# Look-ahead depth of the software-pipelined loop in the first RMSNorm-and-transpose phase

A Trainium2 kernel in raw Bass, reviewed for correctness before it was run.

## The reference

~~~python
import jax, jax.numpy as jnp
from jax import lax
import numpy as np
D_MODEL = 1024
BATCH = 1
SEQ = 2048
DEPTH = 2
CHUNK = 64
N_MIXERS = 2
EPS = 1e-6
RET_HEADS = 4
RET_DK = D_MODEL // RET_HEADS
RET_DV = 2 * RET_DK
RET_QK_DIM = RET_HEADS * RET_DK
RET_V_DIM = RET_HEADS * RET_DV
RET_IN_DIM = 2 * RET_QK_DIM + 2 * RET_V_DIM
ROPE_BASE = 10000.0
POOL_WINDOWS = (2, 4, 8, 16)
POOL_GROUPS = len(POOL_WINDOWS)
POOL_GROUP_DIM = D_MODEL // POOL_GROUPS
MOE_GROUPS = 4
MOE_EXPERTS_PER_GROUP = 8
MOE_EXPERTS = MOE_GROUPS * MOE_EXPERTS_PER_GROUP
MOE_TOP_K = 2
MOE_D_FF = 256
MOE_BLOCK_ROWS = 128
kernel_name = "hybrid_retention_pool_hier_moe"
def rmsnorm(x, gain):
    xf = x.astype(jnp.float32)
    inv = lax.rsqrt(jnp.mean(xf * xf, axis=-1, keepdims=True) + EPS)
    return (xf * inv * gain.astype(jnp.float32)).astype(x.dtype)
def rope(x, pos):
    half = x.shape[-1] // 2
    inv_freq = 1.0 / (ROPE_BASE ** (jnp.arange(half, dtype=jnp.float32) / half))
    ang = pos[:, None] * inv_freq[None, :]
    cos = jnp.cos(ang)[None, :, None, :]
    sin = jnp.sin(ang)[None, :, None, :]
    x1, x2 = x[..., :half], x[..., half:]
    return jnp.concatenate([x1 * cos - x2 * sin, x1 * sin + x2 * cos], axis=-1)
def chunk_retention(q, k, v):
    B, H, S, dk = q.shape
    dv = v.shape[-1]
    n_chunks = S // CHUNK
    log_g = jnp.log(1.0 - jnp.exp2(-5.0 - jnp.arange(H, dtype=jnp.float32)))[:, None]
    j = jnp.arange(CHUNK, dtype=jnp.float32)
    intra_decay = jnp.exp(log_g[:, :, None] * jnp.abs(j[:, None] - j[None, :]))
    q_dec = jnp.exp(log_g * (j + 1.0))[None, :, :, None]
    k_dec = jnp.exp(log_g * (CHUNK - 1.0 - j))[None, :, :, None]
    chunk_dec = jnp.exp(log_g * CHUNK)[None, :, :, None]
    qc = q.reshape(B, H, n_chunks, CHUNK, dk)
    kc = k.reshape(B, H, n_chunks, CHUNK, dk)
    vc = v.reshape(B, H, n_chunks, CHUNK, dv)
    scores = jnp.einsum('bhncd,bhnmd->bhncm', qc, kc) * intra_decay[None, :, None]
    intra = jnp.einsum('bhncm,bhnme->bhnce', scores, vc)
    def step(state, inp):
        qn, kn, vn = inp
        cross = jnp.einsum('bhcd,bhde->bhce', qn * q_dec, state)
        state = state * chunk_dec + jnp.einsum('bhcd,bhce->bhde', kn * k_dec, vn)
        return state, cross
    xs = (jnp.moveaxis(qc, 2, 0), jnp.moveaxis(kc, 2, 0), jnp.moveaxis(vc, 2, 0))
    state0 = jnp.zeros((B, H, dk, dv), jnp.float32)
    _, cross = lax.scan(step, state0, xs)
    out = intra + jnp.moveaxis(cross, 0, 2)
    return out.reshape(B, H, S, dv)
def retention_mixer(h, w_in, w_out):
    B, S, _ = h.shape
    proj = h @ w_in
    q = proj[..., :RET_QK_DIM].astype(jnp.float32).reshape(B, S, RET_HEADS, RET_DK)
    k = proj[..., RET_QK_DIM:2 * RET_QK_DIM].astype(jnp.float32).reshape(B, S, RET_HEADS, RET_DK)
    v = proj[..., 2 * RET_QK_DIM:2 * RET_QK_DIM + RET_V_DIM].astype(jnp.float32).reshape(B, S, RET_HEADS, RET_DV)
    g = proj[..., 2 * RET_QK_DIM + RET_V_DIM:].astype(jnp.float32)
    pos = jnp.arange(S, dtype=jnp.float32)
    q = rope(q, pos)
    k = rope(k, pos) * (RET_DK ** -0.5)
    o = chunk_retention(q.transpose(0, 2, 1, 3), k.transpose(0, 2, 1, 3), v.transpose(0, 2, 1, 3))
    mu = jnp.mean(o, axis=-1, keepdims=True)
    var = jnp.mean(jnp.square(o - mu), axis=-1, keepdims=True)
    o = (o - mu) * lax.rsqrt(var + EPS)
    o = o.transpose(0, 2, 1, 3).reshape(B, S, RET_V_DIM)
    return (jax.nn.silu(g) * o).astype(h.dtype) @ w_out
def pool_mixer(h, w_group, scale):
    B, S, D = h.shape
    hg = h.astype(jnp.float32).reshape(B, S, POOL_GROUPS, POOL_GROUP_DIM)
    cs = jnp.concatenate([jnp.zeros((B, 1, POOL_GROUPS, POOL_GROUP_DIM), jnp.float32),
                          jnp.cumsum(hg, axis=1)], axis=1)
    t = jnp.arange(S)[:, None]
    win = jnp.array(POOL_WINDOWS, dtype=jnp.int32)[None, :]
    lo = jnp.maximum(t + 1 - win, 0)
    cnt = (t + 1 - lo).astype(jnp.float32)
    gidx = jnp.arange(POOL_GROUPS)[None, :]
    window_sum = cs[:, 1:] - cs[:, lo, gidx]
    pooled = window_sum / cnt[None, :, :, None] - hg
    y = jnp.einsum('bsgc,gcd->bsgd', pooled.astype(h.dtype), w_group).reshape(B, S, D)
    return y * scale
def hier_moe(h, w_group_router, b_group_router, w_expert_router, b_expert_router,
             w_gate, w_up, w_down):
    B, S, D = h.shape
    T = B * S
    xf = h.reshape(T, D)
    g_logits = (xf @ w_group_router).astype(jnp.float32) + b_group_router.astype(jnp.float32)
    g_prob = jax.nn.softmax(g_logits, axis=-1)
    grp = jnp.argmax(g_logits, axis=-1)
    g_gate = jnp.take_along_axis(g_prob, grp[:, None], axis=-1)
    e_logits = (xf @ w_expert_router).astype(jnp.float32).reshape(T, MOE_GROUPS, MOE_EXPERTS_PER_GROUP)
    e_logits = e_logits + b_expert_router.astype(jnp.float32)[None]
    e_sel = jnp.take_along_axis(e_logits, grp[:, None, None], axis=1)[:, 0]
    top_p, top_i = lax.top_k(jax.nn.softmax(e_sel, axis=-1), MOE_TOP_K)
    top_p = top_p / jnp.sum(top_p, axis=-1, keepdims=True)
    weights = g_gate * top_p
    expert = grp[:, None] * MOE_EXPERTS_PER_GROUP + top_i
    P = T * MOE_TOP_K
    n_blocks = -(-P // MOE_BLOCK_ROWS) + MOE_EXPERTS
    e_flat = expert.reshape(P)
    tok_flat = jnp.repeat(jnp.arange(T, dtype=jnp.int32), MOE_TOP_K)
    w_flat = weights.reshape(P)
    order = jnp.argsort(e_flat)
    e_s, tok_s, w_s = e_flat[order], tok_flat[order], w_flat[order]
    counts = jax.ops.segment_sum(jnp.ones((P,), jnp.int32), e_flat, num_segments=MOE_EXPERTS)
    starts = jnp.cumsum(counts) - counts
    padded = ((counts + MOE_BLOCK_ROWS - 1) // MOE_BLOCK_ROWS) * MOE_BLOCK_ROWS
    pad_ends = jnp.cumsum(padded)
    pad_starts = pad_ends - padded
    dest = pad_starts[e_s] + (jnp.arange(P, dtype=jnp.int32) - starts[e_s])
    buf_tok = jnp.full((n_blocks * MOE_BLOCK_ROWS,), T, jnp.int32).at[dest].set(tok_s)
    buf_w = jnp.zeros((n_blocks * MOE_BLOCK_ROWS,), jnp.float32).at[dest].set(w_s)
    blk_start = jnp.arange(n_blocks, dtype=jnp.int32) * MOE_BLOCK_ROWS
    blk_expert = jnp.minimum(jnp.searchsorted(pad_ends, blk_start, side='right'), MOE_EXPERTS - 1)
    x_pad = jnp.concatenate([xf, jnp.zeros((1, D), xf.dtype)], axis=0)
    def run_block(args):
        idx, e = args
        xb = x_pad[idx]
        hid = jax.nn.silu(xb @ w_gate[e]) * (xb @ w_up[e])
        return hid @ w_down[e]
    ys = lax.map(run_block, (buf_tok.reshape(n_blocks, MOE_BLOCK_ROWS), blk_expert))
    ys = ys * buf_w.reshape(n_blocks, MOE_BLOCK_ROWS, 1).astype(ys.dtype)
    out = jnp.zeros((T + 1, D), xf.dtype).at[buf_tok].add(ys.reshape(-1, D))[:T]
    return out.reshape(B, S, D)
def setup_inputs(seed: int = 0) -> dict:
    key = jax.random.key(seed)
    ks = jax.random.split(key, 16)
    n_ret = (DEPTH + N_MIXERS - 1) // N_MIXERS
    n_pool = DEPTH // N_MIXERS
    nrm = jax.random.normal
    x = nrm(ks[0], (BATCH, SEQ, D_MODEL), jnp.float32)
    norm_mix = 1.0 + 0.02 * nrm(ks[1], (DEPTH, D_MODEL), jnp.float32)
    norm_ffn = 1.0 + 0.02 * nrm(ks[2], (DEPTH, D_MODEL), jnp.float32)
    ret_w_in = nrm(ks[3], (n_ret, D_MODEL, RET_IN_DIM), jnp.float32) * D_MODEL ** -0.5
    ret_w_out = nrm(ks[4], (n_ret, RET_V_DIM, D_MODEL), jnp.float32) * RET_V_DIM ** -0.5
    pool_w = nrm(ks[5], (n_pool, POOL_GROUPS, POOL_GROUP_DIM, POOL_GROUP_DIM), jnp.float32) * POOL_GROUP_DIM ** -0.5
    pool_scale = 0.5 + 0.1 * nrm(ks[6], (n_pool, D_MODEL), jnp.float32)
    moe_w_group = nrm(ks[7], (DEPTH, D_MODEL, MOE_GROUPS), jnp.float32) * D_MODEL ** -0.5
    moe_b_group = 0.01 * nrm(ks[8], (DEPTH, MOE_GROUPS), jnp.float32)
    moe_w_expert = nrm(ks[9], (DEPTH, D_MODEL, MOE_EXPERTS), jnp.float32) * D_MODEL ** -0.5
    moe_b_expert = 0.01 * nrm(ks[10], (DEPTH, MOE_GROUPS, MOE_EXPERTS_PER_GROUP), jnp.float32)
    moe_w_gate = nrm(ks[11], (DEPTH, MOE_EXPERTS, D_MODEL, MOE_D_FF), jnp.float32) * D_MODEL ** -0.5
    moe_w_up = nrm(ks[12], (DEPTH, MOE_EXPERTS, D_MODEL, MOE_D_FF), jnp.float32) * D_MODEL ** -0.5
    moe_w_down = nrm(ks[13], (DEPTH, MOE_EXPERTS, MOE_D_FF, D_MODEL), jnp.float32) * MOE_D_FF ** -0.5
    final_norm = 1.0 + 0.02 * nrm(ks[14], (D_MODEL,), jnp.float32)
    return {"x": x, "norm_mix": norm_mix, "norm_ffn": norm_ffn,
            "ret_w_in": ret_w_in, "ret_w_out": ret_w_out,
            "pool_w": pool_w, "pool_scale": pool_scale,
            "moe_w_group": moe_w_group, "moe_b_group": moe_b_group,
            "moe_w_expert": moe_w_expert, "moe_b_expert": moe_b_expert,
            "moe_w_gate": moe_w_gate, "moe_w_up": moe_w_up, "moe_w_down": moe_w_down,
            "final_norm": final_norm}
def reference(x, norm_mix, norm_ffn, ret_w_in, ret_w_out, pool_w, pool_scale,
              moe_w_group, moe_b_group, moe_w_expert, moe_b_expert,
              moe_w_gate, moe_w_up, moe_w_down, final_norm):
    for layer in range(DEPTH):
        h = rmsnorm(x, norm_mix[layer])
        slot = layer // N_MIXERS
        if layer % N_MIXERS == 0:
            y = retention_mixer(h, ret_w_in[slot], ret_w_out[slot])
        else:
            y = pool_mixer(h, pool_w[slot], pool_scale[slot])
        x = x + y
        h = rmsnorm(x, norm_ffn[layer])
        x = x + hier_moe(h, moe_w_group[layer], moe_b_group[layer],
                         moe_w_expert[layer], moe_b_expert[layer],
                         moe_w_gate[layer], moe_w_up[layer], moe_w_down[layer])
    return rmsnorm(x, final_norm)
_drawn_inputs = setup_inputs
def setup_inputs(seed=0):
    import zlib
    import numpy as np
    out = dict(_drawn_inputs(seed))
    spreads = {}
    factors = {'moe_b_group': 3.237, 'moe_b_expert': 2.675, 'final_norm': 2.873}
    for name, (base, spread) in spreads.items():
        noise = np.random.default_rng([zlib.crc32(name.encode()), seed]).standard_normal(out[name].shape)
        drawn = base * np.exp(spread * noise) if base else spread * noise
        out[name] = __import__('jax').numpy.asarray(drawn.astype(out[name].dtype))
    for name, factor in factors.items():
        out[name] = (out[name] * factor).astype(out[name].dtype)
    return out
~~~

## The kernel before

This version passed the check below.

Parts that the change does not touch are left out, as marked.

~~~python
from contextlib import ExitStack
import numpy as np
import concourse.bass as bass
from concourse import mybir
F32 = mybir.dt.float32
F32R = mybir.dt.float32r
I32 = mybir.dt.int32
ALU = mybir.AluOpType
ACT = mybir.ActivationFunctionType
AX = mybir.AxisListType
P = 128
SEQ = 2048
D = 1024
DC = D // P
TILES = SEQ // P
EPS = 1e-6
HEADS = 4
DK = D // HEADS
DV = 2 * DK
VDIM = HEADS * DV
VC = VDIM // P
CHUNK = 64
ROPE_BASE = 10000.0
WINDOWS = (2, 4, 8, 16)
REACH = max(WINDOWS)
PG = len(WINDOWS)
PGD = D // PG
GROUPS = 4
PER_GROUP = 8
EXPERTS = GROUPS * PER_GROUP
TOPK = 2
FF = 256
FC = FF // P
ROUTES = GROUPS + EXPERTS
BLOCKS = SEQ * TOPK // P + EXPERTS
BIG = 1e30
def ds(start, size):
    return bass.ds(start, size)
def three_pass(pe, out, x_hi, x_lo, w_hi, w_lo, first, last):
    pe.matmul(out, x_hi, w_hi, start=first, stop=False)
    pe.matmul(out, x_hi, w_lo, start=False, stop=False)
    return pe.matmul(out, x_lo, w_hi, start=False, stop=last)
def skewed(eng, n, front, back, unroll):
    def step(t, slot, more=True):
        if more:
            front(t + 1, (slot + 1) % unroll)
        back(t, slot)
    front(0, 0)
    with eng.Fori(0, n // unroll - 1) as i:
        for slot in range(unroll):
            step(unroll * i + slot, slot)
    for slot in range(unroll):
        step(n - unroll + slot, slot, slot < unroll - 1)
def pairs(eng, n, step):
    with eng.Fori(0, n // 2) as i:
        step(2 * i, 0)
        step(2 * i + 1, 1)
class Scope:
    def __init__(self, nc, tag, past):
        self.nc, self.tag, self.ctx, self.ticks = nc, tag, ExitStack(), {}
        self.sems, self.past = [], past
    def __enter__(self):
        self.ctx.__enter__()
        return self
    def __exit__(self, *a):
        self.ctx.__exit__(*a)
        if self.past:
            for sem in self.past[-1].sems:
                self.nc.release_semaphore(sem)
        self.past.append(self)
    def clear_before(self, eng):
        for sem in self.past[-1].sems:
            eng.sem_clear(sem)
    def sb(self, name, shape, dt=F32):
        return self.ctx.enter_context(self.nc.sbuf_tensor(f"{self.tag}_{name}", shape, dt))
    def slots(self, name, n, shape, dt=F32):
        t = self.sb(name, [shape[0], n] + shape[1:], dt)
        return [t[:, i] for i in range(n)]
    def ps(self, name, shape, dt=F32):
        return self.ctx.enter_context(self.nc.psum_tensor(f"{self.tag}_{name}", shape, dt))
    def sem(self, name):
        self.sems.append(self.nc.alloc_semaphore(f"{self.tag}_{name}"))
        return self.sems[-1]
    def passed(self, eng):
        eng.sem_inc(self.ticks[eng.engine], 1)
    def block(self):
        for name in ("PE", "DVE", "Activation", "Pool", "SP"):
            self.ticks[mybir.EngineType[name]] = self.sem(f"passed_{name}")
        return self.ctx.enter_context(self.nc.Block())
def moe_phase(nc, past, tag, h, w_gate, w_up, w_down, y_rows, token_of_row, block_of_expert, ident):
    with Scope(nc, tag, past) as s:
        raw_gate = s.slots("raw_gate", 2, [P, DC, FF])
        raw_up = s.slots("raw_up", 2, [P, DC, FF])
        raw_down = s.slots("raw_down", 2, [P, FC, D])
        gu_hi = s.slots("gu_hi", 2, [P, DC, 2 * FF], F32R)
        gu_lo = s.slots("gu_lo", 2, [P, DC, 2 * FF], F32R)
        dn_hi = s.slots("dn_hi", 2, [P, FC, D], F32R)
        dn_lo = s.slots("dn_lo", 2, [P, FC, D], F32R)
        rows = s.sb("rows", [P, D])
        row_index = s.sb("row_index", [P, 1], I32)
        x_hi = s.sb("x_hi", [P, DC, P], F32R)
        x_lo = s.sb("x_lo", [P, DC, P], F32R)
        silu = s.sb("silu", [P, FC, P])
        hid = s.sb("hid", [P, FC, P])
        hT_hi = s.sb("hT_hi", [P, FC, P], F32R)
        hT_lo = s.sb("hT_lo", [P, FC, P], F32R)
        y = s.sb("y", [P, 2, D])
        ps_x = s.ps("ps_x", [P, DC, P])
        ps_gu = [s.ps(f"ps_gu{j}", [P, 4, P]) for j in range(FC)]
        ps_hT = [s.ps(f"ps_hT{j}", [P, 512]) for j in range(FC)]
        ps_y = s.ps("ps_y", [P, D])
        warm = s.sb("warm", [P, 1])
        ones_set = s.sem("ones_set")
        warmed = s.sem("warmed")
        gate_landed = [s.sem(f"gate_landed{i}") for i in range(2)]
        up_landed = [s.sem(f"up_landed{i}") for i in range(2)]
        down_landed = [s.sem(f"down_landed{i}") for i in range(2)]
        w_hi_ready = s.sem("w_hi_ready")
        gu_split = s.sem("gu_split")
        dn_split = s.sem("dn_split")
        index_ready = s.sem("index_ready")
        rows_landed = s.sem("rows_landed")
        xT_ready = s.sem("xT_ready")
        x_hi_ready = s.sem("x_hi_ready")
        x_split = s.sem("x_split")
        gu_ready = s.sem("gu_ready")
        silu_ready = s.sem("silu_ready")
        hid_ready = s.sem("hid_ready")
        hT_ready = s.sem("hT_ready")
        hT_hi_ready = s.sem("hT_hi_ready")
        hT_split = s.sem("hT_split")
        y_summed = s.sem("y_summed")
        y_left = s.sem("y_left")
        y_right = s.sem("y_right")
        y_stored = s.sem("y_stored")
        y_free = s.sem("y_free")
        CHUNKS = 6
        HI_ORDER = (4, 0, 5, 1, 2, 3)
        def chunk(buf, par, k):
            if k < 4:
                half, up = k // 2, k % 2
                c = slice(half * DC // 2, (half + 1) * DC // 2)
                if buf is None:
                    return (raw_up if up else raw_gate)[par][:, c, :]
                return buf[0][par][:, c, up * FF:(up + 1) * FF]
            if buf is None:
                return raw_down[par][:, k - 4, :]
            return buf[1][par][:, k - 4, :]
        HI, LO = (gu_hi, dn_hi), (gu_lo, dn_lo)
        landed = [gate_landed, up_landed, gate_landed, up_landed, down_landed, down_landed]
        def over_blocks(eng, e, first_step, step, ready=None):
            b0 = eng.value_load(block_of_expert[0:1, ds(e, 1)], min_val=0, max_val=BLOCKS - 1)
            b1 = eng.value_load(block_of_expert[0:1, ds(e + 1, 1)], min_val=1, max_val=BLOCKS)
            if ready:
                eng.wait_ge(*ready)
            first_step(b0)
            with eng.If(b1 > b0 + 1):
                with eng.Fori(b0 + 1, b1) as b:
                    step(b)
        def over_experts(eng, body):
            with eng.Fori(0, EXPERTS // 2 - 1) as i:
                body(2 * i, 0, True)
                body(2 * i + 1, 1, True)
            body(EXPERTS - 2, 0, True)
            body(EXPERTS - 1, 1, False)
        blk = s.block()
        @blk.sync
        def _(sp):
            def load(e, par, wait):
                if wait:
                    sp.wait_ge(gu_split, 4 * (e - 1))
                sp.dma_start(raw_gate[par][:, :, :], w_gate[e].rearrange("(c p) f -> p c f", p=P)
                             ).then_inc(gate_landed[par], 16)
                sp.dma_start(raw_up[par][:, :, :], w_up[e].rearrange("(c p) f -> p c f", p=P)
                             ).then_inc(up_landed[par], 16)
                if wait:
                    sp.wait_ge(dn_split, 2 * (e - 1))
                sp.dma_start(raw_down[par][:, :, :], w_down[e].rearrange("(c p) d -> p c d", p=P)
                             ).then_inc(down_landed[par], 16)
            load(0, 0, False)
            load(1, 1, False)
            with sp.Fori(1, EXPERTS // 2) as i:
                load(2 * i, 0, True)
                load(2 * i + 1, 1, True)
        @blk.gpsimd
        def _(pool):
            pool.memset(warm[:, :], 1.0).then_inc(ones_set, 1)
            s.clear_before(pool)
            def gather(b):
                if not (isinstance(b, int) and b == 0):
                    pool.wait_ge(xT_ready, 2 * b)
                pool.tensor_copy(row_index[:, :], token_of_row[:, ds(b, 1)]).then_inc(index_ready, 1)
                pool.wait_ge(index_ready, 1)
                pool.wait_ge(index_ready, b + 1)
                pool.indirect_dma_start(
                    out=rows[:, :], out_offset=None, in_=h[:, :],
                    in_offset=bass.IndirectOffsetOnAxis(ap=row_index[:, 0:1], axis=0),
                ).then_inc(rows_landed, 16)
            def split_down(e, par):
                for k in (4, 5):
                    pool.wait_ge(w_hi_ready, CHUNKS * e + HI_ORDER.index(k) + 1)
                    pool.tensor_tensor(chunk(LO, par, k), chunk(None, par, k),
                                       chunk(HI, par, k).bitcast(F32), ALU.subtract).then_inc(dn_split, 1)
            def step(b, fill=lambda: None):
                gather(b + 2)
                fill()
                pool.wait_ge(y_left, b + 1)
                pool.wait_ge(y_right, b + 1)
# ... lines 209 to 251 left out
                        pair = (e + 1) // 2 if isinstance(e, int) else (e + 1 - (1 - par)) // 2
                        block(b, lambda k: split_w(e + 1, pair, 1 - par, k))
                    else:
                        block(b, lambda k: None)
                over_blocks(act, e, first, lambda b: block(b, lambda k: None))
            act.wait_ge(ones_set, 1)
            act.activation(warm[:, :], warm[:, :], ACT.Silu).then_inc(warmed, 1)
            for k in HI_ORDER:
                split_w(0, 0, 0, k)
            for j in range(2):
                split_x(0, j)
            over_experts(act, expert)
        @blk.vector
        def _(dve):
            def split_w(e, par, k):
                dve.wait_ge(w_hi_ready, CHUNKS * e + HI_ORDER.index(k) + 1)
                dve.tensor_tensor(chunk(LO, par, k), chunk(None, par, k),
                                  chunk(HI, par, k).bitcast(F32), ALU.subtract).then_inc(gu_split, 1)
            def split_x(b, j):
                c = slice(4 * j, 4 * j + 4)
                dve.wait_ge(x_hi_ready, 2 * b + j + 1)
                dve.tensor_tensor(x_lo[:, c, :], ps_x[:, c, :], x_hi[:, c, :].bitcast(F32),
                                  ALU.subtract).then_inc(x_split, 1)
            def block(b, fill):
                for j in range(FC):
                    fill(j)
                    dve.wait_ge(silu_ready, 2 * b + j + 1)
                    dve.tensor_tensor(hid[:, j, :], silu[:, j, :], ps_gu[j][:, 1, :], ALU.mult).then_inc(hid_ready, 1)
                for j in range(FC):
                    dve.wait_ge(hT_hi_ready, 2 * b + j + 1)
                    dve.tensor_tensor(hT_lo[:, j, :], ps_hT[j][:, 0:P], hT_hi[:, j, :].bitcast(F32),
                                      ALU.subtract).then_inc(hT_split, 1)
                    split_x(b + 1, j)
                for k in range(2, 4):
                    fill(k)
                dve.wait_ge(y_summed, 2 * b + 2)
                dve.wait_ge(y_free, b + 1)
                s.passed(dve)
                dve.tensor_copy(y[:, ds(b % 2, 1), D // 2:D].rearrange("p a d -> p (a d)"), ps_y[:, D // 2:D]).then_inc(y_right, 1)
            def expert(e, par, more):
                if more:
                    first = lambda b: block(b, lambda k: split_w(e + 1, 1 - par, k))
                else:
                    first = lambda b: block(b, lambda k: None)
                over_blocks(dve, e, first, lambda b: block(b, lambda k: None))
            for k in range(4):
                split_w(0, 0, k)
            for j in range(2):
                split_x(0, j)
            over_experts(dve, expert)
        @blk.tensor
        def _(pe):
            def transpose_rows(b):
                pe.wait_ge(rows_landed, 16 * (b + 1))
                for j in range(2):
                    for c in range(4 * j, 4 * j + 4):
                        last = pe.transpose(ps_x[:, c, :], rows[:, c * P:(c + 1) * P], ident[:, :])
                    last.then_inc(xT_ready, 1)
            def block(e, par, b):
                pe.wait_ge(x_split, 2 * b + 2)
                for j in range(FC):
                    for c in range(DC):
                        units = [w[par][:, c, :].rearrange("p (a j n) -> p j a n", a=2, j=FC)[:, j]
                                 for w in (gu_hi, gu_lo)]
                        last = three_pass(pe, ps_gu[j][:, 0:2, :], x_hi[:, c, :], x_lo[:, c, :],
                                          *units, c == 0, c == DC - 1)
                    last.then_inc(gu_ready, 1)
                for j in range(FC):
                    pe.wait_ge(hid_ready, 2 * b + j + 1)
                    pe.transpose(ps_hT[j][:, 0:P], hid[:, j, :], ident[:, :]).then_inc(hT_ready, 1)
                    if j == 0:
                        transpose_rows(b + 1)
                pe.wait_ge(dn_split, 2 * (e + 1))
                pe.wait_ge(y_left, b)
                pe.wait_ge(y_right, b)
                for c in range(FC):
                    pe.wait_ge(hT_split, 2 * b + c + 1)
                    for n in range(2):
                        cols = slice(n * D // 2, (n + 1) * D // 2)
                        last = three_pass(pe, ps_y[:, cols], hT_hi[:, c, :], hT_lo[:, c, :],
                                          dn_hi[par][:, c, cols], dn_lo[par][:, c, cols], c == 0, c == FC - 1)
                        if c == FC - 1:
                            last.then_inc(y_summed, 1)
            def expert(e, par, more):
                over_blocks(pe, e, lambda b: block(e, par, b), lambda b: block(e, par, b),
                            ready=(gu_split, 4 * (e + 1)))
            transpose_rows(0)
            over_experts(pe, expert)
def norm_transpose_phase(nc, past, x, gain, hT, ident, ident_table):
    with Scope(nc, "norm0", past) as s:
        gain_b = s.sb("gain_b", [P, D])
        x_in = s.slots("x_in", 4, [P, D])
        square = s.sb("square", [P, D])
        sumsq = s.slots("sumsq", 2, [P, 1])
        mean_eps = s.slots("mean_eps", 2, [P, 1])
        power = s.sb("power", [P, 1])
        rstd = s.slots("rstd", 2, [P, 1])
        hn = s.slots("hn", 2, [P, D])
        ps_t = [s.ps(f"ps_t{i}", [P, DC, P]) for i in range(2)]
        ident_landed = s.sem("ident_landed")
        gain_landed = s.sem("gain_landed")
        x_landed = [s.sem(f"x_landed{i}") for i in range(4)]
        power_set = s.sem("power_set")
        sumsq_ready = s.sem("sumsq_ready")
        mean_ready = s.sem("mean_ready")
        rstd_ready = s.sem("rstd_ready")
        hn_ready = s.sem("hn_ready")
        transposed = s.sem("transposed")
        left_copied = s.sem("left_copied")
        right_copied = s.sem("right_copied")
        blk = s.block()
        H = DC // 2
        @blk.sync
        def _(sp):
            def load(t, slot):
                if not isinstance(t, int):
                    sp.wait_ge(hn_ready, t - 3)
                sp.dma_start(x_in[slot][:, :], x[ds(t * P, P), :]).then_inc(x_landed[slot], 16)
            for t in range(4):
                load(t, t)
                if t == 0:
                    sp.dma_start(gain_b[:, :], gain.rearrange("(a d) -> a d", a=1).to_broadcast([P, D])
                                 ).then_inc(gain_landed, 16)
                    sp.dma_start(ident[:, :], ident_table).then_inc(ident_landed, 16)
            with sp.Fori(1, TILES // 4) as i:
                for slot in range(4):
                    load(4 * i + slot, slot)
        @blk.gpsimd
        def _(pool):
            pool.memset(power[:, :], -0.5).then_inc(power_set, 1)
            pool.wait_ge(power_set, 1)
            def step(t, par):
                pool.wait_ge(sumsq_ready, t + 1)
                s.passed(pool)
                pool.tensor_scalar(mean_eps[par][:, :], sumsq[par][:, :], 1.0 / D, EPS,
                                   ALU.mult, ALU.add).then_inc(mean_ready, 1)
                pool.wait_ge(mean_ready, t + 1)
                pool.tensor_tensor(rstd[par][:, :], mean_eps[par][:, :], power[:, :],
                                   ALU.pow).then_inc(rstd_ready, 1)
            pairs(pool, TILES, step)
        @blk.scalar
        def _(act):
            def front(t, slot):
                par = slot % 2
                act.wait_ge(x_landed[slot], 4 * (t - slot) + 16)
                act.wait_ge(sumsq_ready, t)
                if not isinstance(t, int) or t >= 2:
                    act.wait_ge(rstd_ready, t - 1)
                act.activation(square[:, :], x_in[slot][:, :], ACT.Square,
                               accum_out=sumsq[par][:, :]).then_inc(sumsq_ready, 1)
            def back(t, slot):
                par = slot % 2
                act.wait_ge(transposed, t + 1)
                s.passed(act)
                act.activation(hT[:, 0:H, ds(t * P, P)], ps_t[par][:, 0:H, :], ACT.Copy).then_inc(left_copied, 1)
            skewed(act, TILES, front, back, 4)
        @blk.vector
        def _(dve):
            dve.wait_ge(gain_landed, 16)
            def front(t, slot):
                par = slot % 2
                dve.wait_ge(rstd_ready, t + 1)
                if not isinstance(t, int) or t >= 2:
                    dve.wait_ge(transposed, t - 1)
                dve.scalar_tensor_tensor(out=hn[par][:, :], in0=x_in[slot][:, :], scalar=rstd[par][:, 0:1],
                                         in1=gain_b[:, :], op0=ALU.mult, op1=ALU.mult).then_inc(hn_ready, 1)
            def back(t, slot):
                par = slot % 2
                dve.wait_ge(transposed, t + 1)
                dve.tensor_copy(hT[:, H:DC, ds(t * P, P)], ps_t[par][:, H:DC, :]).then_inc(right_copied, 1)
            skewed(dve, TILES, front, back, 4)
        @blk.tensor
        def _(pe):
            def step(t, par):
                pe.wait_ge(hn_ready, t + 1)
                if not isinstance(t, int) or t >= 2:
                    pe.wait_ge(left_copied, t - 1)
                    pe.wait_ge(right_copied, t - 1)
                for c in range(DC):
                    last = pe.transpose(ps_t[par][:, c, :], hn[par][:, c * P:(c + 1) * P], ident[:, :])
                last.then_inc(transposed, 1)
            pe.wait_ge(ident_landed, 16)
            step(0, 0)
            step(1, 1)
            with pe.Fori(1, TILES // 2) as i:
                step(2 * i, 0)
                step(2 * i + 1, 1)
def retention_phase(nc, past, hT, w_in, rope, decay, mask, qk_rows, gate_rows, y_rows, ident, expert_rows):
    with Scope(nc, "ret", past) as s:
        raw = s.sb("raw", [P, DC, 512])
        w_hi = s.slots("w_hi", 2, [P, DC, 512], F32R)
        w_lo = s.slots("w_lo", 2, [P, DC, 512], F32R)
        x_hi = s.slots("x_hi", 2, [P, DC, P], F32R)
        x_lo = s.slots("x_lo", 2, [P, DC, P], F32R)
        gate = s.slots("gate", 2, [P, DV])
        rope_in = s.slots("rope_in", 2, [P, 3, P])
        qk_dec = s.sb("qk_dec", [P, 2, 2, P])
        sin_part = s.sb("sin_part", [P, 2, 2, P])
        qk_out = s.slots("qk_out", 2, [P, 2, 2, P])
        qk_in = s.slots("qk_in", 2, [P, 4, P])
        qkT = s.sb("qkT", [P, 4, P])
        value = s.sb("value", [P, DV])
        scores = s.sb("scores", [P, P])
        state = s.sb("state", [P, 2, DV])
        stats = s.sb("stats", [P, 6])
        mean_var = s.sb("mean_var", [P, 2])
        var_eps = s.sb("var_eps", [P, 1])
        power = s.sb("power", [P, 1])
        rstd = s.sb("rstd", [P, 1])
        normed = s.sb("normed", [P, DV])
        y_out = s.slots("y_out", 2, [P, DV])
        decay_sb = s.sb("decay_sb", [P, 3 * HEADS])
        mask_sb = s.sb("mask_sb", [P, HEADS, P])
        zeros = s.sb("zeros", [P, 512])
        warm = s.sb("warm", [P, 1])
        ps_p = [s.ps(f"ps_p{i}", [P, 512]) for i in range(2)]
        ps_t = s.ps("ps_t", [P, 4, P])
        ps_s = s.ps("ps_s", [P, 512])
        ps_o = s.ps("ps_o", [P, DV])
        ps_state = s.ps("ps_state", [P, 2, DV])
        consts_landed = s.sem("consts_landed")
        raw_landed = [s.sem(f"raw_landed{i}") for i in range(2)]
        w_hi_ready = s.sem("w_hi_ready")
        w_split = s.sem("w_split")
        x_hi_ready = s.sem("x_hi_ready")
        x_split = s.sem("x_split")
        projected = s.sem("projected")
        consumed = s.sem("consumed")
        gate_stored = [s.sem(f"gate_stored{i}") for i in range(2)]
        rope_landed = [s.sem(f"rope_landed{i}") for i in range(2)]
        rope_parts = s.sem("rope_parts")
        roped = s.sem("roped")
        qk_stored = [s.sem(f"qk_stored{i}") for i in range(2)]
        qk_landed = [s.sem(f"qk_landed{i}") for i in range(2)]
        gate_landed = [s.sem(f"gate_landed{i}") for i in range(2)]
        qk_transposed = s.sem("qk_transposed")
        qkT_ready = s.sem("qkT_ready")
        scored = s.sem("scored")
        masked = s.sem("masked")
        mixed = s.sem("mixed")
        outer_ready = s.sem("outer_ready")
        state_ready = s.sem("state_ready")
        stats_ready = s.sem("stats_ready")
        mean_ready = s.sem("mean_ready")
        var_ready = s.sem("var_ready")
        power_set = s.sem("power_set")
        rstd_ready = s.sem("rstd_ready")
        normed_ready = s.sem("normed_ready")
        y_ready = s.sem("y_ready")
        y_stored = [s.sem(f"y_stored{i}") for i in range(2)]
        zeros_set = s.sem("zeros_set")
        zeros_stored = s.sem("zeros_stored")
        blk = s.block()
        T = TILES
        FIRST_SPARE = SEQ * TOPK
        ZR = (BLOCKS * P - FIRST_SPARE) // (HEADS * T)
        QK, GATE, VALUE = KINDS = range(3)
        HB = (T // 2) // 2
        def passes(eng, body):
            with eng.Fori(0, HEADS // 2) as hp:
                for hh in range(2):
                    for kind in KINDS:
                        after = 2 * hp + 1 if hh == 0 else 2 - 2 * hp
                        body(kind, 2 * hp + hh, 6 * hp + 3 * hh + kind, (3 * hh + kind) % 2, after)
        def over_tiles(eng, tile, half):
            with eng.Fori(0, HB) as i:
                tile(2 * i, 0, i, True)
                tile(2 * i + 1, 1, i, True)
            half(0)
            with eng.Fori(HB, T // 2 - 1) as i:
                tile(2 * i, 0, i, True)
                tile(2 * i + 1, 1, i, True)
            tile(T - 2, 0, T // 2 - 1, False)
            tile(T - 1, 1, T // 2 - 1, False)
            half(1)
        @blk.sync
        def _(sp):
            sp.dma_start(decay_sb[:, :], decay).then_inc(consts_landed, 16)
            sp.dma_start(mask_sb[:, :, :], mask).then_inc(consts_landed, 16)
            def load_half(kind, h, j):
                rows = w_in[j * (D // 2):(j + 1) * (D // 2), :].rearrange("(c p) n -> p c n", p=P)
                c = slice(4 * j, 4 * j + 4)
                if kind == QK:
                    sp.dma_start(raw[:, c, 0:DK], rows[:, :, ds(h * DK, DK)]).then_inc(raw_landed[j], 16)
                    sp.dma_start(raw[:, c, DK:2 * DK], rows[:, :, ds(D + h * DK, DK)]).then_inc(raw_landed[j], 16)
                else:
                    base = 2 * D + (VDIM if kind == GATE else 0)
                    sp.dma_start(raw[:, c, :], rows[:, :, ds(base + h * DV, DV)]).then_inc(raw_landed[j], 32)
            def load_rope(t, par, used):
                if used is not None:
                    sp.wait_ge(rope_parts, used)
                sp.dma_start(rope_in[par][:, :, :], rope[ds(t * P, P), :].rearrange("p (a d) -> p a d", a=3)
                             ).then_inc(rope_landed[par], 16)
            load_half(QK, 0, 0)
            load_half(QK, 0, 1)
            sp.wait_ge(zeros_set, 1)
            for j in range(2):
                sp.wait_ge(w_split, 8 * (j + 1))
                load_half(GATE, 0, j)
            load_rope(0, 0, None)
            load_rope(1, 1, None)
            def one_pass(kind, h, p, slot, after):
                def half(j):
                    sp.wait_ge(w_split, T * (p + 1) + 8 * (j + 1))
                    s.passed(sp)
                    load_half((kind + 2) % 3, h if kind == QK else after, j)
                    s.passed(sp)
                def load_qk(t, par):
                    g = h * T + t
                    sp.dma_start(qk_in[par][:, :, :].rearrange("p a d -> p (a d)"),
                                 qk_rows[ds(g * P, P), :]).then_inc(qk_landed[par], 16)
                def load_gate(t, par):
                    g = h * T + t
                    sp.dma_start(gate[par][:, :], gate_rows[ds(g * P, P), :]).then_inc(gate_landed[par], 16)
                def tile(t, par, i, more):
                    g, G = h * T + t, p * T + t
                    if kind == GATE:
                        sp.wait_ge(consumed, G + 2)
                        sp.dma_start(gate_rows[ds(g * P, P), :], gate[par][:, :]).then_inc(gate_stored[par], 16)
                    elif kind == QK:
                        sp.wait_ge(roped, g + 1)
                        sp.dma_start(qk_rows[ds(g * P, P), :], qk_out[par][:, :, :, :].rearrange(
                            "p a b d -> p (a b d)")).then_inc(qk_stored[par], 16)
                        load_rope(t + 2 if more else par, par, 3 * (g + 1))
                    else:
                        sp.wait_ge(y_ready, g + 1)
# ... lines 578 to 666 left out
        def _(dve):
# ... lines 668 to 718 left out
            def one_pass(kind, h, p, slot, after):
# ... lines 720 to 723 left out
                def tile(t, par, i, more):
                    G = p * T + t
# ... lines 726 to 773 left out
class Tail:
# ... lines 775 to 800 left out
    def load_consts(self, sp):
# ... lines 802 to 811 left out
        sp.dma_start(self.bias_b[:, GROUPS:ROUTES],
                     b_expert.rearrange("g e -> (g e)").rearrange("(a g) -> a g", a=1).to_broadcast([P, EXPERTS])
                     ).then_inc(self.consts, 16)
    def wait_consts(self, eng):
        eng.wait_ge(self.consts, 80)
    def store_x(self, sp, t, par):
        sp.wait_ge(self.xn_ready, t + 1)
# ... lines 819 to 822 left out
    def drain_stores(self, sp):
        for i in range(2):
            sp.wait_ge(self.xn_stored[i], 8 * TILES)
        sp.wait_ge(self.hn_stored, 16 * TILES)
    def xn_free(self, dve, t, par):
        dve.wait_ge(self.xn_stored[par], 8 * (t - par))
# ... lines 829 to 864 left out
    def keep_logits(self, dve, t):
        dve.wait_ge(self.routed, t + 1)
        self.s.passed(dve)
        dve.tensor_tensor(self.logits[:, ds(t, 1), :].rearrange("p a r -> p (a r)"), self.ps_r[:, 0:ROUTES],
                          self.bias_b[:, :], ALU.add).then_inc(self.logits_ready, 1)
def staggered(eng, step, stages):
    def which(i):
        return [0 <= i - k < TILES for k in range(stages)]
    lead = stages - 1
    n = (TILES - lead - 2) // 2
    for i in range(lead):
        step(i, i % 2, which(i))
    with eng.Fori(0, n) as j:
        step(2 * j + lead, lead % 2, [True] * stages)
        step(2 * j + lead + 1, (lead + 1) % 2, [True] * stages)
    for i in range(lead + 2 * n, TILES + stages - 1):
        step(i, i % 2, which(i))
def output_projection_phase(nc, past, x, y_rows, w_out, gain, router, bias, x_rows, h_rows, logits, ident):
    with Scope(nc, "outp", past) as s:
# ... lines 884 to 905 left out
        NG = VC // 4
        @blk.sync
        def _(sp):
# ... lines 909 to 918 left out
            def step(i, par, has):
# ... lines 920 to 927 left out
                if has[2]:
                    tail.store_h(sp, i - 2)
                if has[0] and not (isinstance(i, int) and i >= TILES - 1):
                    sp.wait_ge(y_transposed, NG * i + 2)
                    load_y(i + 1, 0)
# ... lines 933 to 937 left out
        def _(pool):
            s.clear_before(pool)
            pool.memset(power[:, :], -0.5).then_inc(power_set, 1)
            pool.wait_ge(power_set, 1)
            with pool.Fori(0, TILES) as t:
                tail.invert(pool, t, power[:, :])
        @blk.scalar
# ... lines 945 to 1027 left out
def dispatch_phase(nc, past, tag, logits, consts, weight, row_of_token, token_of_row, block_of_expert):
    T = TILES
# ... lines 1030 to 1272 left out
def pool_phase(nc, past, x_in_rows, y_rows, weight, row_of_token, gain_mix, windows, w_pool, scale,
               gain, router, bias, x_rows, h_rows, logits, ident):
    with Scope(nc, "pool", past) as s:
# ... lines 1276 to 1295 left out
        def _(sp):
# ... lines 1297 to 1304 left out
            def step(i, par, has):
                if has[0] and not (isinstance(i, int) and i >= TILES - 1):
                    comb.load(sp, i + 1, 1 - par)
                if has[2]:
# ... lines 1309 to 1314 left out
        def _(pool):
# ... lines 1316 to 1320 left out
            def step(i, par, has):
                if has[0]:
                    comb.invert(pool, i, power[:, :], hp_ready)
                    if not (isinstance(i, int) and i >= TILES - 2):
                        comb.gather(pool, i + 2, par)
                if has[1]:
# ... lines 1327 to 1410 left out
def final_phase(nc, past, x_in_rows, y_rows, weight, row_of_token, gain, out):
    with Scope(nc, "final", past) as s:
# ... lines 1413 to 1420 left out
        def _(sp):
            comb.load_gain(sp)
            comb.load(sp, 0, 0)
            def step(i, par, has):
                if has[0] and not (isinstance(i, int) and i >= TILES - 1):
                    comb.load(sp, i + 1, 1 - par)
                if has[1]:
# ... lines 1428 to 1430 left out
            for i in range(2):
                sp.wait_ge(y_stored[i], 8 * TILES)
        @blk.gpsimd
        def _(pool):
# ... lines 1435 to 1439 left out
            def step(i, par, has):
                if has[0]:
                    comb.invert(pool, i, power[:, :], y_ready)
                    if not (isinstance(i, int) and i >= TILES - 2):
                        comb.gather(pool, i + 2, par)
            staggered(pool, step, 2)
# ... lines 1446 to 1465 left out
def trunk(nc, a, c, out):
    x = a["x"].rearrange("b s d -> (b s) d")
    out = out.rearrange("b s d -> (b s) d")
    def scratch(name, shape):
        return nc.dram_tensor(name, shape, F32).ap()
# ... lines 1471 to 1477 left out
    with ExitStack() as ctx:
        def sb(name, shape, dt=F32):
            return ctx.enter_context(nc.sbuf_tensor(name, shape, dt))
        ident = sb("ident", [P, P])
        logits = sb("logits", [P, TILES, ROUTES])
        weight = sb("weight", [P, TOPK, TILES])
        row_of_token = sb("row_of_token", [P, TOPK, TILES], I32)
        token_of_row = sb("token_of_row", [P, BLOCKS + 2], I32)
        block_of_expert = sb("block_of_expert", [1, EXPERTS + 1], I32)
        with ExitStack() as head:
            hT = head.enter_context(nc.sbuf_tensor("hT", [P, DC, SEQ], F32))
# ... lines 1489 to 1506 left out
def tables():
# ... lines 1508 to 1532 left out
    return {
        "ident": f(np.eye(P)), "rope": f(rope), "decay": f(decay), "mask": f(mask), "band": f(band),
        "upper": f(m < q), "ones": f(np.ones((P, P))), "iota": row(np.arange(P)),
        "token": f(n[:, None] + P * np.arange(TILES)[None, :]),
        "step": row(P * np.arange(1, TILES)), "rank": row(np.arange(EXPERTS, 0, -1)),
    }
_INS = ["x", "norm_mix", "norm_ffn", "ret_w_in", "ret_w_out", "pool_w", "pool_scale", "moe_w_group",
        "moe_b_group", "moe_w_expert", "moe_b_expert", "moe_w_gate", "moe_w_up", "moe_w_down", "final_norm"]
def kernel(**inputs):
# ... lines 1542 to 1545 left out
    def declare(name, array):
        arrays[name] = np.ascontiguousarray(array)
        return nc.dram_tensor(name, arrays[name].shape, mybir.dt.from_np(arrays[name].dtype),
# ... lines 1549 to 1551 left out
    out = nc.dram_tensor("out_y", (1, SEQ, D), F32, kind="ExternalOutput").ap()
# ... lines 1553 to 1556 left out
~~~

## The change

The helper `skewed` gains a `depth` argument, so an engine can run its `front` stage several tiles ahead of its `back` stage. In `norm_transpose_phase` the ScalarE loop now uses depth 2: the sum of squares for tile t+2 is issued before the engine stops to wait for the transpose of tile t. The VectorE loop keeps its look-ahead of one tile. The aim is to take the ACT evacuation wait off the path that feeds the Pool's rstd computation.

~~~diff
--- before.py
+++ after.py
@@ -39,19 +39,20 @@
 def three_pass(pe, out, x_hi, x_lo, w_hi, w_lo, first, last):
     pe.matmul(out, x_hi, w_hi, start=first, stop=False)
     pe.matmul(out, x_hi, w_lo, start=False, stop=False)
     return pe.matmul(out, x_lo, w_hi, start=False, stop=last)
-def skewed(eng, n, front, back, unroll):
+def skewed(eng, n, front, back, unroll, depth):
+    for t in range(depth):
+        front(t, t % unroll)
     def step(t, slot, more=True):
         if more:
-            front(t + 1, (slot + 1) % unroll)
+            front(t + depth, (slot + depth) % unroll)
         back(t, slot)
-    front(0, 0)
     with eng.Fori(0, n // unroll - 1) as i:
         for slot in range(unroll):
             step(unroll * i + slot, slot)
     for slot in range(unroll):
-        step(n - unroll + slot, slot, slot < unroll - 1)
+        step(n - unroll + slot, slot, slot < unroll - depth)
 def pairs(eng, n, step):
     with eng.Fori(0, n // 2) as i:
         step(2 * i, 0)
         step(2 * i + 1, 1)
@@ -403,9 +404,9 @@
                 par = slot % 2
                 act.wait_ge(transposed, t + 1)
                 s.passed(act)
                 act.activation(hT[:, 0:H, ds(t * P, P)], ps_t[par][:, 0:H, :], ACT.Copy).then_inc(left_copied, 1)
-            skewed(act, TILES, front, back, 4)
+            skewed(act, TILES, front, back, 4, 2)
         @blk.vector
         def _(dve):
             dve.wait_ge(gain_landed, 16)
             def front(t, slot):
@@ -418,9 +419,9 @@
             def back(t, slot):
                 par = slot % 2
                 dve.wait_ge(transposed, t + 1)
                 dve.tensor_copy(hT[:, H:DC, ds(t * P, P)], ps_t[par][:, H:DC, :]).then_inc(right_copied, 1)
-            skewed(dve, TILES, front, back, 4)
+            skewed(dve, TILES, front, back, 4, 1)
         @blk.tensor
         def _(pe):
             def step(t, par):
                 pe.wait_ge(hn_ready, t + 1)
~~~

## The check

The check is the build for the chip, then a run in the instruction-level simulator with its race detector on. The run must end, and the outputs must be finite and agree with the reference within bounds. The ways it can end:

A. it passes
B. a data race: two accesses to the same memory (SBUF, PSUM or DRAM) that nothing orders, a PSUM bank conflict among them
C. a semaphore race: a wait that different increments can meet, or an increment or clear that is not ordered with a wait and can change what the wait sees
D. deadlock or hang: instructions wait on each other for ever, whether the build finds the cycle, the simulator stops, or the run times out
E. NaN or inf turns up in an output or on the way
F. wrong values: finite, but they differ from the reference by more than the check allows
G. a read of memory that was never written or still holds another tile's data, or an access out of bounds
H. the build refuses the kernel: no space, an operand or instruction that the hardware rules do not allow, or a check of the builder such as low-precision accumulation
I. the chip stops the program with an error

## The review, before the run

**Loop arithmetic.** With n=16 and unroll=4, `Fori(0, 3)` covers t=0..11 and the tail covers 12..15. At depth 2 the prologue runs F0 and F1, the loop issues F2..F13, and the tail issues F14 and F15 (`slot < unroll - depth`). At depth 1 the order is exactly the old one. The slot `(slot + depth) % unroll` equals (t+2)%4, and `4 * (t - slot) + 16` gives 16, 32, 48, 64 per slot. Both visible callers pass the new argument.

**Order on ACT.** Before: F0 | F1 B0 F2 B1 F3 B2. After: F0 F1 | F2 B0 F3 B1 F4 B2. So F(t) used to follow B(t-2), and now it precedes it.

**Safe:**
- `x_in[slot]`: the reload waits `hn_ready >= t-3`, so hn(t-4) has finished reading. The Square read of that tile comes earlier in the same chain. Each slot has its own semaphore with one DMA in flight.
- `square`: `act.wait_ge(sumsq_ready, t)` orders its successive writes.
- `sumsq[par]`: F(t) waits `rstd_ready >= t-1`, so Pool has consumed sumsq(t-2). `mean_eps[par]` is covered by the same chain.
- `hn[par]`: DVE F(t) waits `transposed >= t-1`, so PE has read hn(t-2).
- `ps_t[par]`: PE step t waits for both copies of tile t-2. The [128, 8, 128] fp32 tile is 4 KiB per partition, so ACT and DVE drain different 2 KiB banks.
- `hT`: ACT and DVE write disjoint chunk halves.

**Deadlock.** F(t+2) needs rstd(t) and the load of tile t+2, which needs hn(t-2). B(t) needs transposed(t), and PE step t needs copies only up to t-2. Every dependency points to an earlier item, so no cycle appears. Each counter has one incrementing engine and only rises within the phase.

**Least trusted: `rstd`, two slots.** Pool writes `rstd[t%2]` in step t. DVE reads the same bytes as `scalar=rstd[par][:, 0:1]` in hn(t-2). Pool's step contains no wait on `hn_ready`. It waits only `sumsq_ready >= t+1` and its own `mean_ready`. The protection against overwriting must therefore come through ACT's F(t).

In the old order it did: hn(t-2) → `hn_ready` → PE transpose t-2 → `transposed >= t-1` in B(t-2) → F(t) in program order → `sumsq_ready` t+1 → Pool's write.

In the new order F(t) has passed, besides the wait on its own `sumsq_ready >= t`, only:
- B(t-3), which implies hn(t-3);
- `x_landed` for tile t, which implies hn(t-4) at most;
- `rstd_ready >= t-1`, which says rstd(t-2) was *written*, not read.

None of these covers hn(t-2).

Concretely, at t=2 rstd(0) releases both DVE hn(0) and, once x_in[2] has landed, ACT F2. F2 raises `sumsq_ready` to 3, then Pool computes mean(2) and writes `rstd[0]`. Nothing orders that write after DVE's read of `rstd[0]` in hn(0), which is additionally gated by `gain_landed`. The same pair recurs for every t≥2.

The margin is also thin. The Trainium skill's ScalarE and VectorE pages put a 1024-element fp32 Square and a two-input fp32 DVE op at about a microsecond each, so the overwrite can come near the end of the reading instruction. Even where timing lets DVE read first and the values come out right, the pair remains an unordered read and write of SBUF by two engines, which the race detector should report.

Repairs would be a third rstd slot, where B(t-3) would suffice, or `pool.wait_ge(hn_ready, t - 1)` before the rstd write for t≥2.

**Numerics.** The arithmetic is unchanged. Wrong values would need the overwrite to beat the read, and the race report should come first.

Chances: A 7%, B 85%, C 3%, D 2%, E 0.5%, F 1%, G 0.5%, H 1%, I 0%.

Forecast: B

## The result

The version failed with a data race.

~~~text
RaceCondition: Single-core race (core 0)
WRITE(norm0_rstd) without proper synchronization with prior op READ(norm0_rstd) which is DVE instruction #1, but this WRITE is only synchronized with DVE instructions through #0.
Prior Instruction I-249 : DVE TensorScalarPtr wait:S[norm0_rstd_ready]>=1 out=[dt.float32@norm0_hn_set:[[2048, 128], [1, 1024]]] in=[dt.float32@norm0_x_in_set:[[4096, 128], [1, 1024]], dt.float32@norm0_rstd_set:[[2, 128], [1, 1]], dt.float32@norm0_gain_b_set:[[1024, 128], [1, 1024]]] op0=AluOpType.mult reverse0=False op1=AluOpType.mult reverse1=False apply_transpose=False is_tensor_scalar_addr=False is_scalar_tensor_tensor=True is_tensor_tensor_scan=False negate_second_output=False  update:S[norm0_hn_ready]++1
Current Instruction I-128 :  PL TensorTensor wait:S[norm0_mean_ready]>=R[Pool_tmp_122] out=[dt.float32@norm0_rstd_set:[[2, 128], [1, 1]]] in=[dt.float32@norm0_mean_eps_set:[[2, 128], [1, 1]], dt.float32@norm0_power_set:[[1, 128], [1, 1]]] op=AluOpType.pow  update:S[norm0_rstd_ready]++1
~~~

## The repair

A later version passed the same check. Against the failing version:

~~~diff
--- before.py
+++ after.py
@@ -46,22 +46,18 @@
     def step(t, slot, more=True):
         if more:
             front(t + depth, (slot + depth) % unroll)
         back(t, slot)
     with eng.Fori(0, n // unroll - 1) as i:
         for slot in range(unroll):
             step(unroll * i + slot, slot)
     for slot in range(unroll):
         step(n - unroll + slot, slot, slot < unroll - depth)
-def pairs(eng, n, step):
-    with eng.Fori(0, n // 2) as i:
-        step(2 * i, 0)
-        step(2 * i + 1, 1)
 class Scope:
     def __init__(self, nc, tag, past):
         self.nc, self.tag, self.ctx, self.ticks = nc, tag, ExitStack(), {}
         self.sems, self.past = [], past
     def __enter__(self):
         self.ctx.__enter__()
         return self
     def __exit__(self, *a):
         self.ctx.__exit__(*a)
@@ -337,22 +333,22 @@
                 over_blocks(pe, e, lambda b: block(e, par, b), lambda b: block(e, par, b),
                             ready=(gu_split, 4 * (e + 1)))
             transpose_rows(0)
             over_experts(pe, expert)
 def norm_transpose_phase(nc, past, x, gain, hT, ident, ident_table):
     with Scope(nc, "norm0", past) as s:
         gain_b = s.sb("gain_b", [P, D])
         x_in = s.slots("x_in", 4, [P, D])
         square = s.sb("square", [P, D])
-        sumsq = s.slots("sumsq", 2, [P, 1])
-        mean_eps = s.slots("mean_eps", 2, [P, 1])
+        sumsq = s.slots("sumsq", 4, [P, 1])
+        mean_eps = s.slots("mean_eps", 4, [P, 1])
         power = s.sb("power", [P, 1])
-        rstd = s.slots("rstd", 2, [P, 1])
+        rstd = s.slots("rstd", 4, [P, 1])
         hn = s.slots("hn", 2, [P, D])
         ps_t = [s.ps(f"ps_t{i}", [P, DC, P]) for i in range(2)]
         ident_landed = s.sem("ident_landed")
         gain_landed = s.sem("gain_landed")
         x_landed = [s.sem(f"x_landed{i}") for i in range(4)]
         power_set = s.sem("power_set")
         sumsq_ready = s.sem("sumsq_ready")
         mean_ready = s.sem("mean_ready")
         rstd_ready = s.sem("rstd_ready")
@@ -375,52 +371,52 @@
                                  ).then_inc(gain_landed, 16)
                     sp.dma_start(ident[:, :], ident_table).then_inc(ident_landed, 16)
             with sp.Fori(1, TILES // 4) as i:
                 for slot in range(4):
                     load(4 * i + slot, slot)
         @blk.gpsimd
         def _(pool):
             pool.memset(power[:, :], -0.5).then_inc(power_set, 1)
             pool.wait_ge(power_set, 1)
-            def step(t, par):
+            def step(t, slot):
                 pool.wait_ge(sumsq_ready, t + 1)
                 s.passed(pool)
-                pool.tensor_scalar(mean_eps[par][:, :], sumsq[par][:, :], 1.0 / D, EPS,
+                pool.tensor_scalar(mean_eps[slot][:, :], sumsq[slot][:, :], 1.0 / D, EPS,
                                    ALU.mult, ALU.add).then_inc(mean_ready, 1)
                 pool.wait_ge(mean_ready, t + 1)
-                pool.tensor_tensor(rstd[par][:, :], mean_eps[par][:, :], power[:, :],
+                pool.tensor_tensor(rstd[slot][:, :], mean_eps[slot][:, :], power[:, :],
                                    ALU.pow).then_inc(rstd_ready, 1)
-            pairs(pool, TILES, step)
+            with pool.Fori(0, TILES // 4) as i:
+                for slot in range(4):
+                    step(4 * i + slot, slot)
         @blk.scalar
         def _(act):
             def front(t, slot):
                 par = slot % 2
                 act.wait_ge(x_landed[slot], 4 * (t - slot) + 16)
                 act.wait_ge(sumsq_ready, t)
-                if not isinstance(t, int) or t >= 2:
-                    act.wait_ge(rstd_ready, t - 1)
                 act.activation(square[:, :], x_in[slot][:, :], ACT.Square,
-                               accum_out=sumsq[par][:, :]).then_inc(sumsq_ready, 1)
+                               accum_out=sumsq[slot][:, :]).then_inc(sumsq_ready, 1)
             def back(t, slot):
                 par = slot % 2
                 act.wait_ge(transposed, t + 1)
                 s.passed(act)
                 act.activation(hT[:, 0:H, ds(t * P, P)], ps_t[par][:, 0:H, :], ACT.Copy).then_inc(left_copied, 1)
             skewed(act, TILES, front, back, 4, 2)
         @blk.vector
         def _(dve):
             dve.wait_ge(gain_landed, 16)
             def front(t, slot):
                 par = slot % 2
                 dve.wait_ge(rstd_ready, t + 1)
                 if not isinstance(t, int) or t >= 2:
                     dve.wait_ge(transposed, t - 1)
-                dve.scalar_tensor_tensor(out=hn[par][:, :], in0=x_in[slot][:, :], scalar=rstd[par][:, 0:1],
+                dve.scalar_tensor_tensor(out=hn[par][:, :], in0=x_in[slot][:, :], scalar=rstd[slot][:, 0:1],
                                          in1=gain_b[:, :], op0=ALU.mult, op1=ALU.mult).then_inc(hn_ready, 1)
             def back(t, slot):
                 par = slot % 2
                 dve.wait_ge(transposed, t + 1)
                 dve.tensor_copy(hT[:, H:DC, ds(t * P, P)], ps_t[par][:, H:DC, :]).then_inc(right_copied, 1)
             skewed(dve, TILES, front, back, 4, 1)
         @blk.tensor
         def _(pe):
             def step(t, par):
~~~

## Which parts matter

Each of these was run through the same check:

- the repair without its part at lines 55 to 58 (from `def pairs(eng, n, step):`) of the failing version: passed the check
- only the part of the repair at lines 384 to 392 (from `def step(t, par):`) of the failing version: was refused by the build ("IndexError: list index out of range /   line 1492, in trunk: norm_transpose_phase(nc, past, x, a["norm_mix"][0], hT, ident, c["ident"]) /   line 380, in norm_transpose_phase: @blk.gpsimd")
- only the part of the repair at lines 399 to 402 (from `if not isinstance(t, int) or t >= 2:`) of the failing version: was refused by the build ("IndexError: list index out of range /   line 406, in _: skewed(act, TILES, front, back, 4, 2) /   line 52, in skewed: step(unroll * i + slot, slot)")
- only the part of the repair at lines 417 to 417 (from `dve.scalar_tensor_tensor(out=hn[par][:, :], in0=x_in[slot][:, :], scal`) of the failing version: was refused by the build ("IndexError: list index out of range /   line 423, in _: skewed(dve, TILES, front, back, 4, 1) /   line 52, in skewed: step(unroll * i + slot, slot)")
- the repair without its part at lines 346 to 349 (from `sumsq = s.slots("sumsq", 2, [P, 1])`) of the failing version: was refused by the build ("IndexError: list index out of range /   line 1486, in trunk: norm_transpose_phase(nc, past, x, a["norm_mix"][0], hT, ident, c["ident"]) /   line 376, in norm_transpose_phase: @blk.gpsimd")
- the repair without its part at lines 399 to 402 (from `if not isinstance(t, int) or t >= 2:`) of the failing version: read memory that it had not written, or went out of bounds ("RuntimeError: Attempt to read data for sbuf tensor norm0_sumsq (id: 16) accessed memory that's uninitialized")

## Why

`rstd = s.slots("rstd", 2, [P, 1])` gives tiles t and t-2 the same bytes. Pool writes them in step t. DVE reads them in hn(t-2) through `scalar=rstd[par][:, 0:1]`. Pool never waits on a DVE counter. Its step waits only `sumsq_ready`, at t+1, and its own `mean_ready`. Any order between the read and the next write must therefore arrive through ACT's Square of tile t, F(t), which raises `sumsq_ready` to t+1.

At depth 1 ACT ran F0, F1, B0, F2, so F2 came after B0. B0 waits `transposed` at 1. PE step 0, which raises it, waits `hn_ready` at 1, and hn(0) raises that. The read was therefore ordered before the write.

At depth 2 ACT runs F0, F1, F2, B0. F2 now waits for three things:
- `x_landed[2]`, whose first load waits for nothing;
- `sumsq_ready` at 2;
- `rstd_ready` at 1, which says that rstd(0) was written, not that it was read.

Pool can then finish step 2 and write `rstd[0]` with no edge from hn(0).

The message fits this pair. The prior DVE read waits the literal `S[norm0_rstd_ready]>=1`. That is `dve.wait_ge(rstd_ready, t + 1)` with t=0, in the prologue. The write is Pool's pow, with a register wait, inside the loop. It is not tile 0's write, since hn(0) waits for that one. Tile 4's write would be covered: F4 follows B1, which implies hn(1). That leaves t=2. For later tiles the same gap remains, since F(t) follows only B(t-3), which implies hn(t-3).

**What cures it.** The repair gives `rstd` four slots, and Pool and DVE both index them by `slot`. The bytes written in step t were then last read by hn(t-4). F(t) still follows B(t-3), which implies hn(t-3) and, in DVE order, hn(t-4). The edge is real, so this is a cure and not a silenced check. Depth 2 is kept.

**What the runs decide.** Removing `pairs` is cleanup: the repair without that part passed. Each of the three index parts alone, and the repair without the slot counts, was refused with `IndexError: list index out of range`. Those runs show only that two slots are too few for the new indices. Leaving out the ACT part made the run stop on uninitialized `norm0_sumsq`: ACT still wrote `sumsq[par]` while Pool read `sumsq[slot]`.

**What they do not settle.** That ACT part both drops the wait on `rstd_ready` and changes the sumsq index, so whether dropping the wait mattered is open. By the code the wait has no part in the race, and with four `sumsq` slots it can go because F(t)'s chain through hn(t-3) already shows that Pool has finished with sumsq(t-4). No run separates `rstd` from `sumsq` and `mean_eps` in the slot change. By the code only `rstd` needs more slots for this race, provided that ACT's wait on `rstd_ready` stays to guard a two-slot `sumsq` (not run). A smaller alternative keeps two slots and adds `pool.wait_ge(hn_ready, t - 1)` before the pow for t≥2 (not run).

## On a chip

It can do harm, depending on timing: if hn(0) starts late, for instance because `gain_landed` comes only after Pool's step 2 has written `rstd[0]`, it would scale tile 0 with tile 2's rstd and give finite wrong values. This rests on the code and on the Trainium skill's architecture overview, which says that engines run in parallel and are ordered only by semaphores; nothing shown measures how often it would happen.

## The review in hindsight

The review named the right letter, buffer, engines and first pair: "Nothing orders that write after DVE's read of `rstd[0]` in hn(0)". The step that decided it was writing out ACT's order before and after the change. It then asked what F(t) still implies about DVE, and refused to count `rstd_ready >= t-1` as proof of a read.

Two side remarks are weaker. "The overwrite can come near the end of the reading instruction" is offered as evidence of a thin margin. The skill page on DVE scalar operands says a pointer scalar is converted on load, so an overwrite near the end may do nothing; an hn that starts late is the clearer danger. The proposed "third rstd slot" is enough by the count of edges. It would not fit these loops as written, though: they pick slots by literal index with unrolls of 2 and 4 over 16 tiles, and the passing repair used four. Neither remark affects the forecast.

## What to carry to other kernels

When a software pipeline gets deeper on one engine, list every buffer in the phase whose slots are reused, including those that this engine never touches. Its old program order may have been the only link from a reader on one engine to the next writer on another. A wait on "was written" does not release a slot; look for an edge that starts at the last reader. When a slot count grows, change the writer's and the reader's index together: the run that left the ACT index behind read a `sumsq` slot that nothing had written.
